# Storage of the masked near-bias tiles in the selected-block attention scores

A Trainium2 kernel in Tile, reviewed for correctness before it was run.

## The reference

~~~python
import math
import jax, jax.numpy as jnp
from jax import lax
import numpy as np
D_MODEL = 1024
BATCH = 1
SEQ = 1024
DEPTH = 1
GDN_HEADS = 4
GDN_DK = 128
GDN_DV = 128
GDN_CONV = 4
GDN_CHUNK = 64
MLSTM_HEADS = 4
MLSTM_DK = 128
MLSTM_DV = 128
MLSTM_CHUNK = 64
NSA_HEADS = 8
NSA_GROUPS = 2
NSA_HPG = NSA_HEADS // NSA_GROUPS
NSA_DH = 64
CMP_BLOCK = 32
CMP_STRIDE = 16
SEL_BLOCK = 64
SEL_TOPN = 4
WINDOW = 512
Q_BLOCK = 128
REL_BUCKETS = 32
REL_MAX_DIST = 128
N_BRANCH = 3
BRANCH_W = 512
D_FF = -(-8 * D_MODEL // (3 * 256)) * 256
PLE_DIM = 256
EPS = 1e-6
NEG = -1e30
FORCE_SCORE = 1e4
IN_SIZES = [
    GDN_HEADS * GDN_DK, GDN_HEADS * GDN_DK, GDN_HEADS * GDN_DV, GDN_HEADS * GDN_DV, GDN_HEADS, GDN_HEADS,
    MLSTM_HEADS * MLSTM_DK, MLSTM_HEADS * MLSTM_DK, MLSTM_HEADS * MLSTM_DV, MLSTM_HEADS * MLSTM_DV, MLSTM_HEADS, MLSTM_HEADS,
    NSA_HEADS * NSA_DH] + [NSA_GROUPS * NSA_DH] * 6 + [NSA_HEADS * 3, N_BRANCH * D_MODEL]
D_IN = sum(IN_SIZES)
kernel_name = "hybrid_gdn_mlstm_nsa_block"
def rms_f32(x, g):
    xf = x.astype(jnp.float32)
    return xf * lax.rsqrt(jnp.mean(xf * xf, -1, keepdims=True) + EPS) * g.astype(jnp.float32)
def rmsnorm(x, g):
    return rms_f32(x, g).astype(x.dtype)
def l2norm(x):
    return x * lax.rsqrt(jnp.sum(x * x, -1, keepdims=True) + 1e-6)
def split_cols(y, sizes):
    return jnp.split(y, np.cumsum(sizes)[:-1].tolist(), axis=-1)
def causal_conv(x, w):
    K, C = w.shape
    return lax.conv_general_dilated(x, w[:, None, :].astype(x.dtype), window_strides=(1,),
                                    padding=[(K - 1, 0)], dimension_numbers=('NWC', 'WIO', 'NWC'),
                                    feature_group_count=C)
def to_chunks(t, L):
    Bsz, S, H, d = t.shape
    return t.reshape(Bsz, S // L, L, H, d).transpose(1, 0, 3, 2, 4)
def from_chunks(t):
    N, Bsz, H, L, d = t.shape
    return t.transpose(1, 0, 3, 2, 4).reshape(Bsz, N * L, H, d)
def rel_bucket(dist):
    max_exact = REL_BUCKETS // 2
    d = jnp.maximum(dist, 0)
    df = jnp.maximum(d, 1).astype(jnp.float32)
    large = max_exact + (jnp.log(df / max_exact) / math.log(REL_MAX_DIST / max_exact)
                         * (REL_BUCKETS - max_exact)).astype(jnp.int32)
    large = jnp.minimum(large, REL_BUCKETS - 1)
    return jnp.where(d < max_exact, d, large)
def masked_softmax(s, valid):
    s = jnp.where(valid, s.astype(jnp.float32), NEG)
    e = jnp.exp(s - jnp.max(s, -1, keepdims=True)) * valid
    return e / jnp.maximum(jnp.sum(e, -1, keepdims=True), 1e-30)
def gated_deltanet(q, k, v, z, a, b, conv_w, a_log, dt_bias, norm_w):
    dt = q.dtype
    Bsz, S, _ = q.shape
    H, dk, dv, L = GDN_HEADS, GDN_DK, GDN_DV, GDN_CHUNK
    f32 = jnp.float32
    qkv = jax.nn.silu(causal_conv(jnp.concatenate([q, k, v], -1), conv_w)).astype(f32)
    q, k, v = jnp.split(qkv, [H * dk, 2 * H * dk], axis=-1)
    q = l2norm(q.reshape(Bsz, S, H, dk)) * (dk ** -0.5)
    k = l2norm(k.reshape(Bsz, S, H, dk))
    v = v.reshape(Bsz, S, H, dv)
    beta = jax.nn.sigmoid(b.astype(f32))
    g = -jnp.exp(a_log.astype(f32)) * jax.nn.softplus(a.astype(f32) + dt_bias.astype(f32))
    qc, kc, vc = to_chunks(q, L), to_chunks(k, L), to_chunks(v, L)
    bc = to_chunks(beta[..., None], L)
    gc = jnp.cumsum(to_chunks(g[..., None], L)[..., 0], axis=-1)
    tril = jnp.tril(jnp.ones((L, L), bool))
    strict = jnp.tril(jnp.ones((L, L), bool), -1)
    diff = gc[..., :, None] - gc[..., None, :]
    decay = jnp.where(tril, jnp.exp(jnp.where(tril, diff, 0.0)), 0.0)
    kb = kc * bc
    X = jnp.where(strict, jnp.einsum('nbhid,nbhjd->nbhij', kb, kc) * decay, 0.0)
    eye = jnp.eye(L, dtype=f32)
    T = lax.linalg.triangular_solve(eye + X, jnp.broadcast_to(eye, X.shape), left_side=True,
                                    lower=True, unit_diagonal=True)
    u = T @ (vc * bc)
    w = T @ (kb * jnp.exp(gc)[..., None])
    attn = jnp.einsum('nbhid,nbhjd->nbhij', qc, kc) * decay
    def step(S_, xs):
        q_, k_, u_, w_, attn_, g_ = xs
        v_new = u_ - w_ @ S_
        o = (q_ * jnp.exp(g_)[..., None]) @ S_ + attn_ @ v_new
        gl = g_[..., -1:]
        S_ = S_ * jnp.exp(gl)[..., None] + jnp.einsum('bhld,bhle->bhde', k_ * jnp.exp(gl - g_)[..., None], v_new)
        return S_, o
    S0 = jnp.zeros((Bsz, H, dk, dv), f32)
    _, o = lax.scan(step, S0, (qc, kc, u, w, attn, gc))
    o = from_chunks(o)
    o = rms_f32(o, norm_w) * jax.nn.silu(z.reshape(Bsz, S, H, dv).astype(f32))
    return o.reshape(Bsz, S, H * dv).astype(dt)
def mlstm(q, k, v, o_pre, i_pre, f_pre, b_i, b_f, norm_w):
    dt = q.dtype
    Bsz, S, _ = q.shape
    H, dk, dv, L = MLSTM_HEADS, MLSTM_DK, MLSTM_DV, MLSTM_CHUNK
    f32 = jnp.float32
    q = q.reshape(Bsz, S, H, dk).astype(f32)
    k = k.reshape(Bsz, S, H, dk).astype(f32) * (dk ** -0.5)
    v = v.reshape(Bsz, S, H, dv).astype(f32)
    it = i_pre.astype(f32) + b_i.astype(f32)
    lf = jax.nn.log_sigmoid(f_pre.astype(f32) + b_f.astype(f32))
    qc, kc, vc = to_chunks(q, L), to_chunks(k, L), to_chunks(v, L)
    itc = to_chunks(it[..., None], L)[..., 0]
    bcum = jnp.cumsum(to_chunks(lf[..., None], L)[..., 0], axis=-1)
    tril = jnp.tril(jnp.ones((L, L), bool))
    Dm = jnp.where(tril, bcum[..., :, None] - bcum[..., None, :] + itc[..., None, :], NEG)
    dmax = jnp.max(Dm, -1)
    qk = jnp.einsum('nbhid,nbhjd->nbhij', qc, kc)
    def step(carry, xs):
        Cb, nb, m = carry
        q_, k_, v_, it_, b_, D_, dmax_, qk_ = xs
        a = b_ + m[..., None]
        mt = jnp.maximum(a, dmax_)
        Sm = jnp.exp(D_ - mt[..., None]) * qk_
        si = jnp.exp(a - mt)
        num = si[..., None] * (q_ @ Cb) + Sm @ v_
        den = si * jnp.einsum('bhld,bhd->bhl', q_, nb) + jnp.sum(Sm, -1)
        h = num / jnp.maximum(jnp.abs(den), jnp.exp(-mt))[..., None]
        bl = b_[..., -1]
        ds = bl[..., None] - b_ + it_
        m_new = jnp.maximum(bl + m, jnp.max(ds, -1))
        wk = k_ * jnp.exp(ds - m_new[..., None])[..., None]
        sc = jnp.exp(bl + m - m_new)
        Cb = sc[..., None, None] * Cb + jnp.einsum('bhld,bhle->bhde', wk, v_)
        nb = sc[..., None] * nb + jnp.sum(wk, -2)
        return (Cb, nb, m_new), h
    init = (jnp.zeros((Bsz, H, dk, dv), f32), jnp.zeros((Bsz, H, dk), f32), jnp.zeros((Bsz, H), f32))
    _, h = lax.scan(step, init, (qc, kc, vc, itc, bcum, Dm, dmax, qk))
    h = rms_f32(from_chunks(h), norm_w) * jax.nn.sigmoid(o_pre.reshape(Bsz, S, H, dv).astype(f32))
    return h.reshape(Bsz, S, H * dv).astype(dt)
def nsa(q, k_cmp, v_cmp, k_slc, v_slc, k_win, v_win, gate_pre, q_norm, k_norm, cmp_pe, w_cmp, rel_bias):
    dt = q.dtype
    Bsz, S, _ = q.shape
    H, G, hpg, dh = NSA_HEADS, NSA_GROUPS, NSA_HPG, NSA_DH
    f32 = jnp.float32
    q = rms_f32(q.reshape(Bsz, S, G, hpg, dh), q_norm) * (dh ** -0.5)
    def kv(t):
        return t.reshape(Bsz, S, G, dh).astype(f32)
    n_cmp = (S - CMP_BLOCK) // CMP_STRIDE + 1
    cmp_start = np.arange(n_cmp) * CMP_STRIDE
    cmp_end = cmp_start + CMP_BLOCK - 1
    blk_idx = cmp_start[:, None] + np.arange(CMP_BLOCK)[None]
    def compress(t, pe, w):
        blocks = t[:, blk_idx] + pe.astype(f32)[:, None, :]
        return jnp.einsum('bnlgd,lde->bnge', blocks, w.astype(f32))
    ck = rms_f32(compress(kv(k_cmp), cmp_pe[0], w_cmp[0]), k_norm[0])
    cv = compress(kv(v_cmp), cmp_pe[1], w_cmp[1])
    t_pos = np.arange(S)
    dist_c = (t_pos[:, None] - cmp_end[None]).astype(np.int32)
    valid_c = dist_c >= 0
    bias_c = rel_bias[rel_bucket(jnp.asarray(dist_c))].reshape(S, n_cmp, G, hpg).transpose(2, 3, 0, 1)
    s_c = jnp.einsum('bsgkd,bngd->bgksn', q, ck) + bias_c
    p_c = masked_softmax(s_c, valid_c)
    o_cmp = jnp.einsum('bgksn,bngd->bsgkd', p_c, cv)
    n_sel = S // SEL_BLOCK
    topn = min(SEL_TOPN, n_sel)
    sel_start = np.arange(n_sel) * SEL_BLOCK
    sel_end = sel_start + SEL_BLOCK - 1
    overlap = ((cmp_start[:, None] <= sel_end[None]) & (cmp_end[:, None] >= sel_start[None])).astype(np.float32)
    imp = jnp.einsum('bgksn,nj->bgsj', p_c, jnp.asarray(overlap))
    cur = t_pos // SEL_BLOCK
    jj = np.arange(n_sel)
    forced = (jj[None] == 0) | (jj[None] == cur[:, None])
    causal_blk = jj[None] <= cur[:, None]
    imp = jnp.where(forced, FORCE_SCORE, jnp.where(causal_blk, imp, -1.0))
    _, sel_idx = lax.top_k(imp, topn)
    ks_b = rms_f32(kv(k_slc), k_norm[1]).reshape(Bsz, n_sel, SEL_BLOCK, G, dh).transpose(0, 3, 1, 2, 4)
    vs_b = kv(v_slc).reshape(Bsz, n_sel, SEL_BLOCK, G, dh).transpose(0, 3, 1, 2, 4)
    kw_pad = jnp.pad(rms_f32(kv(k_win), k_norm[2]), ((0, 0), (WINDOW, 0), (0, 0), (0, 0)))
    vw_pad = jnp.pad(kv(v_win), ((0, 0), (WINDOW, 0), (0, 0), (0, 0)))
    nq = S // Q_BLOCK
    q_blocks = q.reshape(Bsz, nq, Q_BLOCK, G, hpg, dh).transpose(1, 0, 2, 3, 4, 5)
    idx_blocks = sel_idx.reshape(Bsz, G, nq, Q_BLOCK, topn).transpose(2, 0, 1, 3, 4)
    rb = rel_bias.reshape(REL_BUCKETS, G, hpg)
    b_ar = jnp.arange(Bsz)[:, None, None, None]
    g_ar = jnp.arange(G)[None, :, None, None]
    Lw = WINDOW + Q_BLOCK
    def block_fn(xs):
        qb, ib, c = xs
        t = c * Q_BLOCK + jnp.arange(Q_BLOCK)
        Ksel = ks_b[b_ar, g_ar, ib].reshape(Bsz, G, Q_BLOCK, topn * SEL_BLOCK, dh)
        Vsel = vs_b[b_ar, g_ar, ib].reshape(Bsz, G, Q_BLOCK, topn * SEL_BLOCK, dh)
        kpos = (ib[..., None] * SEL_BLOCK + jnp.arange(SEL_BLOCK)).reshape(Bsz, G, Q_BLOCK, topn * SEL_BLOCK)
        dist = t[None, None, :, None] - kpos
        bias = rb[rel_bucket(dist), g_ar].transpose(0, 1, 4, 2, 3)
        s = jnp.einsum('bqgkd,bgqnd->bgkqn', qb, Ksel) + bias
        p = masked_softmax(s, (dist >= 0)[:, :, None])
        o_s = jnp.einsum('bgkqn,bgqnd->bqgkd', p, Vsel)
        start = c * Q_BLOCK
        Kw = lax.dynamic_slice_in_dim(kw_pad, start, Lw, axis=1)
        Vw = lax.dynamic_slice_in_dim(vw_pad, start, Lw, axis=1)
        spos = start - WINDOW + jnp.arange(Lw)
        dw = t[:, None] - spos[None]
        valid_w = (dw >= 0) & (dw < WINDOW) & (spos[None] >= 0)
        bias_w = rel_bias[rel_bucket(dw)].reshape(Q_BLOCK, Lw, G, hpg).transpose(2, 3, 0, 1)
        s = jnp.einsum('bqgkd,bngd->bgkqn', qb, Kw) + bias_w
        p = masked_softmax(s, valid_w)
        o_w = jnp.einsum('bgkqn,bngd->bqgkd', p, Vw)
        return o_s, o_w
    o_s, o_w = lax.map(block_fn, (q_blocks, idx_blocks, jnp.arange(nq)))
    o_s = o_s.transpose(1, 0, 2, 3, 4, 5).reshape(Bsz, S, G, hpg, dh)
    o_w = o_w.transpose(1, 0, 2, 3, 4, 5).reshape(Bsz, S, G, hpg, dh)
    gates = jax.nn.sigmoid(gate_pre.astype(f32)).reshape(Bsz, S, G, hpg, 3)
    out = gates[..., 0:1] * o_cmp + gates[..., 1:2] * o_s + gates[..., 2:3] * o_w
    return out.reshape(Bsz, S, H * dh).astype(dt)
def setup_inputs(seed: int = 0) -> dict:
    key = jax.random.key(seed)
    ks = jax.random.split(key, 26)
    f32 = jnp.float32
    def nrm(k, shape, scale):
        return jax.random.normal(k, shape, f32) * scale
    def gain(k, shape):
        return 1.0 + 0.02 * jax.random.normal(k, shape, f32)
    dt_init = jnp.exp(jax.random.uniform(ks[5], (DEPTH, GDN_HEADS), f32, math.log(1e-3), math.log(1e-1)))
    return {
        "x": nrm(ks[0], (BATCH, SEQ, D_MODEL), 1.0),
        "p": nrm(ks[1], (DEPTH, BATCH, SEQ, PLE_DIM), 1.0),
        "rel_bias": nrm(ks[2], (REL_BUCKETS, NSA_HEADS), 0.3),
        "norm_mix": gain(ks[3], (DEPTH, D_MODEL)),
        "w_in": nrm(ks[4], (DEPTH, D_MODEL, D_IN), D_MODEL ** -0.5),
        "conv_w": nrm(ks[6], (DEPTH, GDN_CONV, 2 * GDN_HEADS * GDN_DK + GDN_HEADS * GDN_DV), GDN_CONV ** -0.5),
        "gdn_a_log": jnp.log(jax.random.uniform(ks[7], (DEPTH, GDN_HEADS), f32, 1.0, 16.0)),
        "gdn_dt_bias": dt_init + jnp.log(-jnp.expm1(-dt_init)),
        "gdn_norm": gain(ks[8], (DEPTH, GDN_DV)),
        "mlstm_b_i": nrm(ks[9], (DEPTH, MLSTM_HEADS), 0.1),
        "mlstm_b_f": jnp.linspace(3.0, 6.0, MLSTM_HEADS, dtype=f32)[None] + nrm(ks[10], (DEPTH, MLSTM_HEADS), 0.1),
        "mlstm_norm": gain(ks[11], (DEPTH, MLSTM_DV)),
        "nsa_q_norm": gain(ks[12], (DEPTH, NSA_DH)),
        "nsa_k_norm": gain(ks[13], (DEPTH, 3, NSA_DH)),
        "nsa_cmp_pe": nrm(ks[14], (DEPTH, 2, CMP_BLOCK, NSA_DH), 0.02),
        "nsa_w_cmp": nrm(ks[15], (DEPTH, 2, CMP_BLOCK, NSA_DH, NSA_DH), (CMP_BLOCK * NSA_DH) ** -0.5),
        "w_branch": nrm(ks[16], (DEPTH, N_BRANCH, BRANCH_W, D_MODEL), BRANCH_W ** -0.5),
        "w_out": nrm(ks[17], (DEPTH, D_MODEL, D_MODEL), D_MODEL ** -0.5),
        "norm_ffn": gain(ks[18], (DEPTH, D_MODEL)),
        "w_ffn_in": nrm(ks[19], (DEPTH, D_MODEL, 2 * D_FF), D_MODEL ** -0.5),
        "w_ffn_out": nrm(ks[20], (DEPTH, D_FF, D_MODEL), D_FF ** -0.5),
        "norm_ple": gain(ks[21], (DEPTH, D_MODEL)),
        "w_ple_gate": nrm(ks[22], (DEPTH, D_MODEL, D_MODEL), D_MODEL ** -0.5),
        "w_ple_proj": nrm(ks[23], (DEPTH, PLE_DIM, D_MODEL), PLE_DIM ** -0.5),
    }
def reference(x, p, rel_bias, norm_mix, w_in, conv_w, gdn_a_log, gdn_dt_bias, gdn_norm, mlstm_b_i, mlstm_b_f,
              mlstm_norm, nsa_q_norm, nsa_k_norm, nsa_cmp_pe, nsa_w_cmp, w_branch, w_out, norm_ffn, w_ffn_in,
              w_ffn_out, norm_ple, w_ple_gate, w_ple_proj):
    Bsz, S, D = x.shape
    h = x
    for l in range(DEPTH):
        u = rmsnorm(h, norm_mix[l])
        (aq, ak, av, az, aa, ab,
         bq, bk, bv, bo, bi, bf,
         cq, ckc, cvc, cks, cvs, ckw, cvw, cg, mg) = split_cols(u @ w_in[l], IN_SIZES)
        y_a = gated_deltanet(aq, ak, av, az, aa, ab, conv_w[l], gdn_a_log[l], gdn_dt_bias[l], gdn_norm[l])
        y_b = mlstm(bq, bk, bv, bo, bi, bf, mlstm_b_i[l], mlstm_b_f[l], mlstm_norm[l])
        y_c = nsa(cq, ckc, cvc, cks, cvs, ckw, cvw, cg, nsa_q_norm[l], nsa_k_norm[l], nsa_cmp_pe[l],
                  nsa_w_cmp[l], rel_bias)
        ys = jnp.stack([y_a, y_b, y_c], axis=2)
        br = jnp.einsum('bsnc,ncd->bsnd', ys, w_branch[l])
        gates = jax.nn.sigmoid(mg.astype(jnp.float32)).reshape(Bsz, S, N_BRANCH, D).astype(br.dtype)
        merged = jnp.sum(gates * br, axis=2)
        h = h + merged @ w_out[l]
        u = rmsnorm(h, norm_ffn[l])
        gt, up = jnp.split(u @ w_ffn_in[l], 2, axis=-1)
        h = h + (jax.nn.silu(gt) * up) @ w_ffn_out[l]
        u = rmsnorm(h, norm_ple[l])
        h = h + jax.nn.sigmoid(u @ w_ple_gate[l]) * (p[l] @ w_ple_proj[l])
    return h
_drawn_inputs = setup_inputs
def setup_inputs(seed=0):
    import zlib
    import numpy as np
    out = dict(_drawn_inputs(seed))
    spreads = {}
    factors = {'norm_mix': 3.625,
     'gdn_norm': 36.568,
     'mlstm_b_i': 200.0,
     'mlstm_norm': 64.0,
     'nsa_q_norm': 25.491,
     'nsa_k_norm': 23.418,
     'nsa_cmp_pe': 42.454,
     'norm_ffn': 12.476,
     'norm_ple': 200.0,
     'rel_bias': 22.053,
     'p': 8.0,
     'w_ple_gate': 8.0,
     'w_ple_proj': 8.0}
    for name, (base, spread) in spreads.items():
        noise = np.random.default_rng([zlib.crc32(name.encode()), seed]).standard_normal(out[name].shape)
        drawn = base * np.exp(spread * noise) if base else spread * noise
        out[name] = __import__('jax').numpy.asarray(drawn.astype(out[name].dtype))
    for name, factor in factors.items():
        out[name] = (out[name] * factor).astype(out[name].dtype)
    return out
~~~

## The kernel before

This version passed the check below.

Parts that the change does not touch are left out, as marked.

~~~python
import math
from contextlib import ExitStack, contextmanager
import numpy as np
import concourse.bass as bass
import concourse.tile as tile
from concourse import mybir
from concourse._compat import with_exitstack
from concourse.ap import AP
F32 = mybir.dt.float32
F32R = mybir.dt.float32r
I32 = mybir.dt.int32
AF = mybir.ActivationFunctionType
OP = mybir.AluOpType
AX = mybir.AxisListType
P = 128
S = 1024
D = 1024
NT = S // P
KC = D // P
DFF = 2816
NFP = DFF // 256
W_BUFS = 4, 5
NORM_LAG = 6.0
A_BUFS = {"u": 8, "x": 6, "c": 11}
B_BUFS = 10
L_BUFS = 71
ATT_RATE = 3.8
MG_ATT = 10
NORM_AT = [1, 3]
TRX_AT = [0, 0, 1, 1, 3, 3, 4, 4, 7, 8, 9, 10, 11, 12, 13, 14]
FOLLOW_AT = 12
CONST_AT = 2
WARM = 48
COMBINE_LAG = 8.0
CMP_AT = 1, 3
GATES_AHEAD = 4
X_AHEAD = 4
EPS = 1e-6
NEG = -1e30
BIG = 1e9
_CONST_COLS = {}
_SETUP_COLS = {}
# ... lines 43 to 108 left out
_MG = ([0, 1, 2], [3, 4, 5], [6, 7], [8, 9], [10, 11])
# ... lines 110 to 179 left out
_CH = {"mix": (0, 8), "ffn": (8, 8), "ple": (16, 8), "conv": (24, 48), "gdn": (72, 1), "mls": (73, 1),
# ... lines 181 to 183 left out
_HALF = range(0, 4), range(4, 8)
class Trunk:
# ... lines 186 to 203 left out
    def a4(self, name, dt=F32, tag="c"):
        return self.apool.tile([P, 1032], dt, tag=tag, name=name, bufs=A_BUFS[tag])
    def b2(self, name, dt=F32):
        return self.bpool.tile([P, 512], dt, tag="b", name=name, bufs=B_BUFS)
    def s2(self, name):
        return self.stage.tile([P, 512], F32, tag="s", name=name)
    def l2(self, name, dt=F32, pool=None):
        return (pool or self.late).tile([P, 512], dt, tag="l", name=name)
# ... lines 212 to 219 left out
    def small(self, name, shape, dt=F32, bufs=None):
        return self.spool.tile(list(shape), dt, tag=name, name=name, **({"bufs": bufs} if bufs else {}))
    def ps(self, name, tag="sd"):
        return self.psum.tile([P, 512], F32, tag=tag, name=name, bufs=self.psbufs[tag])
# ... lines 224 to 296 left out
    def in_order(self):
# ... lines 298 to 302 left out
        for i in list(emitted[n:]):
            if i.name in self.loose:
                continue
            if i.engine in last:
                self.tc.add_manual_dep(i, last[i.engine], mybir.DependencyInfo(
# ... lines 308 to 312 left out
    def run_blocks(self, blocks, rate, both=0, first=None, fetch=None):
# ... lines 314 to 321 left out
        def load(i):
            if i < n:
                self.raw[i] = []
                for q in range(4):
                    t = self.wpool.tile([P, 512], F32, tag="wraw", name="wraw", bufs=W_BUFS[0])
# ... lines 327 to 330 left out
        def halve(i):
            if i < n:
# ... lines 333 to 336 left out
                for t in parts:
                    hi = self.wpool.tile([P, 512], F32R, tag="whi", name="whi", bufs=W_BUFS[1])
                    lo = self.wpool.tile([P, 512], F32R, tag="wlo", name="wlo", bufs=W_BUFS[1])
# ... lines 340 to 416 left out
    def to_channels(self, xns, kc, gain):
# ... lines 418 to 421 left out
        t = self.upool.tile([P, 1024], F32R, tag="u", name="u") if hf else self.a4("u", F32R, "u")
# ... lines 423 to 425 left out
    def setup(self):
        nc = self.nc
        self.ident = self.cpool.tile([P, P], F32, name="ident")
        ch = self.cpool.tile([P, self.chan_d.shape[1]], F32, name="chan")
# ... lines 430 to 437 left out
    def setup2(self):
        nc = self.nc
        self.pts = [self.b2("pt") for _ in range(4)]
        for i in range(4):
            nc.sync.dma_start(self.pts[i][:, :].rearrange("p (t c) -> p t c", t=2),
# ... lines 443 to 445 left out
        c = self.c128 = self.spool.tile([P, self.c128_d.shape[1] - P], F32, name="c128")
# ... lines 447 to 469 left out
    def load_constants(self):
        nc = self.nc
        self.rowp = self.b2("rowp")
        nc.sync.dma_start(self.c128, self.c128_d[:, P:])
        nc.sync.dma_start(self.rowp[:, :260], bc(self.rowp_d, [P, 260]))
# ... lines 475 to 507 left out
    def gates_side(self):
# ... lines 509 to 512 left out
        for tt in range(NT):
            self.tr(ps[:, tt * 40:tt * 40 + 40], self.gaterows[:40, tt * P:tt * P + P])
        gm = self.b2("gm")[:, :320].rearrange("p (t c) -> p t c", c=40)
        nc.scalar.activation(gm, ps[:, :320].rearrange("p (t c) -> p t c", c=40), AF.Copy)
        yield
        z = gm[:, :, 0:8]
        tmp = self.b2("g_tmp")
        az = tmp[:, 0:64].rearrange("p (t c) -> p t c", c=8)
        nc.vector.scalar_tensor_tensor(az, z, -1.0, z, OP.mult, OP.max)
# ... lines 522 to 535 left out
        tot = sm("tot", [P, NT, 8])
        alls = self.b2("alltot")[:, :128].rearrange("p (e t c) -> p e t c", e=2, c=8)
        gl2 = tmp[:, 64:128]
        ps = self.ps("gcum")
# ... lines 540 to 566 left out
        self.tr(ps[:32, :P], s.rearrange("p t c -> p (t c)"))
        srow = self.b2("m_srow")[:32, :P]
        nc.vector.tensor_copy(srow, ps[:32, :P])
        crow = self.b2("m_crow")[:32, :P]
        for e in range(2):
            sl = slice(64 * e, 64 * e + 64)
# ... lines 573 to 580 left out
        for e in range(2):
            self.mm(ps[:, 32 * e:32 * e + 32], self.selm[:, 2 + e], cmx.rearrange("p t c -> p (t c)"))
        mt4 = self.b2("m_tmp")[:, :256].rearrange("p (n h t e) -> p n h t e", n=4, h=4, e=2)
        bl, dsm, mn, mp = (mt4[:, i] for i in range(4))
        for e in range(2):
# ... lines 586 to 625 left out
    def row_bcast(self, col, name):
        nc = self.nc
        d = self.b2(name + "_d")
        d3 = d[:, :].rearrange("p (t c) -> p t c", c=64)
        nc.gpsimd.tensor_tensor(d3, bc(self.stacki.unsqueeze(1), [P, NT, 64]),
# ... lines 631 to 676 left out
    def gdn_solve(self, h):
# ... lines 678 to 680 left out
        H = range(2)
# ... lines 682 to 720 left out
        yield
        dm = self.b2("decay")
        d3 = dm[:, :].rearrange("p (t c) -> p t c", c=64)
        nc.vector.tensor_tensor(d3, dps[:, :].rearrange("p (t c) -> p t c", c=64), c3(self.cum[:, :, h]), OP.subtract)
# ... lines 725 to 733 left out
        for hf in H:
            ps = self.ps("gram")
            for c in range(8):
# ... lines 737 to 740 left out
                self.mm(ps[pb:pb + 64, co + 64:co + 128], kc, qc)
            z = self.b2("za")[:, :].rearrange("p (t w i) -> p t w i", w=2, i=64)
            za.append(z)
            nc.vector.tensor_tensor(z, ps[:, :].rearrange("p (t w i) -> p t w i", w=2, i=64),
# ... lines 745 to 750 left out
        V, W = r3(self.b2("gV")), r3(self.b2("gW"))
# ... lines 752 to 762 left out
        for e in range(1, 6):
# ... lines 764 to 766 left out
            Q = r3(self.b2("gQ"))
# ... lines 768 to 772 left out
            if e < 5:
                ps2 = self.ps("levw")
                for c in range(16):
                    self.mm(ch(r3(ps2), c), ch(V, c), ch(Q, c))
                W2 = r3(self.b2("gW"))
                nc.vector.tensor_tensor(W2, W, r3(ps2), OP.add)
                W = W2
            V2 = r3(self.b2("gV"))
            nc.vector.tensor_tensor(V2, V, r3(ps), OP.add)
            V = V2
# ... lines 783 to 793 left out
    def gdn_scan(self, h):
# ... lines 795 to 797 left out
        H = range(2)
# ... lines 799 to 875 left out
    def mls_side(self, h):
        nc = self.nc
        st = self.ml[h]
        H = range(2)
# ... lines 880 to 886 left out
        E = self.b2("mE")
# ... lines 888 to 892 left out
        for c in range(16):
            sl = slice(64 * c, 64 * c + 64)
            self.mm(r3(ps)[64 * (c % 2):64 * (c % 2) + 64, c // 2], st["k"][:, sl], st["q"][:, sl])
        sm = self.b2("mSm")
        nc.vector.tensor_tensor(sm, ps, E, OP.mult)
        yield
# ... lines 899 to 910 left out
        C = self.small("mC", [P, 129], bufs=2)
        nc.gpsimd.memset(C, 0.0)
        num = self.a4("mnum")[:, :].rearrange("p (t c) -> p t c", c=129)
        for tt in range(NT):
            ops = self.ps("mops")
            for e in range(2):
# ... lines 917 to 920 left out
                if c < 15:
# ... lines 922 to 925 left out
                    C = C2
# ... lines 927 to 961 left out
    def nsa_blocks(self):
# ... lines 963 to 976 left out
        def kv_evac(n, i):
# ... lines 978 to 980 left out
            def f(tt, s, ps):
                sl = slice(tt * P, tt * P + P)
                nc.vector.tensor_copy(st["k" + n][:, sl], ps[:, 0:P])
                nc.scalar.activation(st["v" + n][:, sl], ps[:, P:2 * P], AF.Copy)
                sq = self.b2("nksq")[:, :P]
                nc.scalar.activation(sq, ps[:, :P], AF.Square)
                nc.vector.tensor_reduce(st["kss" + n][:, tt], sq.rearrange("p (g d) -> p g d", d=64), AX.X, OP.add)
# ... lines 988 to 1000 left out
    def nsa_tables(self):
# ... lines 1002 to 1009 left out
        for i in range(0, n, 512):
            w = min(512, n - i)
            oh = self.b2("onehot")
            nc.sync.dma_start(oh[:33, :w], self.c33_d[:, i:i + w])
            ps = self.ps("relps")
# ... lines 1015 to 1017 left out
        scr = self.dpool.tile([8, n], F32, name="relscr")
        for i in range(3):
            w = min(1024, n - 1024 * i)
            nc.sync.dma_start(scr[:, 1024 * i:1024 * i + w], vecs[i][:8, :w])
        yield
        s0 = scr[:, :]
        fl = [self.a4("relflip") for _ in range(2)]
        fc = self.a4("relflipc")
        for i in range(2):
            nc.sync.dma_start(fl[i][:, :1024].rearrange("p (h k) -> p h k", k=256),
                              AP(s0.tensor, s0.offset + 4 * i * n, [[1, P], [n, 4], [1, 256]]))
        fc3 = fc[:, :960].rearrange("p (h k) -> p h k", k=120)
        for a in range(8):
            nc.sync.dma_start(fc3[16 * a:16 * a + 16],
                              AP(s0.tensor, s0.offset + 384 + a, [[128, 16], [n, 8], [1, 120]]))
        yield
        for i in range(4):
            ps = self.ps("nearps")
            self.mm(ps, self.flip, fl[i // 2][:, (i % 2) * 512:(i % 2) * 512 + 512])
            t = self.s2("nearst")
            nc.scalar.activation(t, ps, AF.Copy)
            nc.sync.dma_start(self.tabs[:, 512 * i:512 * i + 512], t)
            self.dump("near", t, i)
        yield
        for i in range(2):
            ps = self.ps("nearps")
            self.mm(ps[:, :480], self.flip, fc[:, 480 * i:480 * i + 480])
            t = self.s2("nearst")
            nc.scalar.activation(t[:, :480], ps[:, :480], AF.Copy)
            nc.sync.dma_start(self.tabs[:, 2048 + 480 * i:2528 + 480 * i], t[:, :480])
        yield
    def nsa_load_tables(self):
        nc = self.nc
        nt = [self.a4("near") for _ in range(2)]
        ct = self.a4("cmpb", tag="x")
        for i in range(2):
            nc.sync.dma_start(nt[i][:, :1024], self.tabs[:, 1024 * i:1024 * i + 1024])
        nc.sync.dma_start(ct[:, :960], self.tabs[:, 2048:3008])
        self.near = [nt[i // 2][:, (i % 2) * 512:(i % 2) * 512 + 512] for i in range(4)]
        self.cmpb = [ct[:, 480 * i:480 * i + 480] for i in range(2)]
    def nsa_keys(self, n, i):
        nc = self.nc
        st = self.ns
        yield from self.need(("nk", n))
        ss = st["kss" + n]
        nc.vector.tensor_scalar(ss, ss, 1.0 / 64, EPS, OP.mult, OP.add)
        r = self.rsqrt(ss, "nk")
        k = st["k" + n]
        st["hh" + n], st["ll" + n] = ([self.a4("k" + w, F32R) for _ in range(2)] for w in ("hh", "ll"))
        for hf in range(2):
            k4 = k[:, hf * 512:hf * 512 + 512].rearrange("p (t g d) -> p t g d", g=2, d=64)
            nc.vector.tensor_tensor(k4, k4, bc(r[:, 4 * hf:4 * hf + 4].unsqueeze(3), [P, 4, 2, 64]), OP.mult)
            nc.vector.tensor_tensor(k4, k4, bc(self.gk[:, i].unsqueeze(1).unsqueeze(1), [P, 4, 2, 64]), OP.mult)
            yield
            hl = [self.a4("k" + w, F32R)[:, :1024].rearrange("p (t g w d) -> p t g w d", t=4, g=2, w=2)
                  for w in ("hht", "llt")]
            for w in range(2):
                nc.scalar.activation(hl[0][:, :, :, w], k4, AF.Copy)
            for w in range(2):
                nc.vector.tensor_tensor(hl[1][:, :, :, w], k4, hl[0][:, :, :, w].bitcast(F32), OP.subtract)
            yield
            for i, dst in enumerate((st["hh" + n], st["ll" + n])):
                for g in range(2):
                    ps = self.ps("khtr")
                    for q in range(4):
                        self.tr(ps[:, q * P:q * P + P], hl[i][:, q, g].rearrange("p w d -> p (w d)"))
                    nc.scalar.activation(dst[g][:, hf * 512:hf * 512 + 512], ps, AF.Copy)
                    yield
        self.flags.add(("nkT", n))
    def nsa_compress(self):
        nc = self.nc
        st = self.ns
        cv = self.small("cv", [P, 64])
        ckr = self.b2("ckr")[:, :64]
        nc.gpsimd.memset(cv, 0.0)
        nc.gpsimd.memset(ckr, 0.0)
        for i, n in enumerate("kv"):
            wt = [self.a4("wcmp")[:, :1024].rearrange("p (l e) -> p l e", e=64) for _ in range(2)]
            for q in range(2):
                nc.sync.dma_start(wt[q], self.wcmp[i].rearrange("p (l e) -> p l e", e=64)[:, 16 * q:16 * q + 16])
            yield from self.need(("nc", n))
            src = st["c" + n][:, 0:1]
            ov = lambda l0: AP(src.tensor, src.offset + l0, [src.ap[0], [1, 16], [16, 63]])
            pe = self.chan["pe"][:, 32 * i:32 * i + 32]
            kp = []
            for q in range(2):
                t = self.a4("kpe")[:, :1008].rearrange("p (l n) -> p l n", n=63)
                nc.vector.tensor_tensor(t, ov(16 * q), bc(pe[:, 16 * q:16 * q + 16].unsqueeze(2), [P, 16, 63]), OP.add)
                kp.append(t)
            yield
            dst = ckr if n == "k" else cv
            ps = self.ps("ncmp")
            for l in range(32):
                for g in range(2):
                    pp = slice(64 * g, 64 * g + 64)
                    self.mm(ps[64 * g:64 * g + 63, :64], kp[l // 16][pp, l % 16], wt[l // 16][pp, l % 16], l == 0, l == 31)
                if l % 8 == 7:
                    yield
            for g in range(2):
                nc.vector.tensor_copy(dst[64 * g:64 * g + 63], ps[64 * g:64 * g + 63, :64])
            yield
        sq = self.b2("ncsq")[:, :64]
        ss = self.small("ncss", [P, 1])
        nc.vector.tensor_tensor(sq, ckr, ckr, OP.mult)
        nc.vector.tensor_reduce(ss, sq, AX.X, OP.add)
        nc.vector.tensor_scalar(ss, ss, 1.0 / 64, EPS, OP.mult, OP.add)
        r = self.rsqrt(ss, "nc")
        nc.vector.scalar_tensor_tensor(ckr, ckr, r, self.gk[:, 0], OP.mult, OP.mult)
        hh = self.b2("nchh")[:, :2 * P].rearrange("p (g w d) -> p g w d", g=2, w=2)
        lo = self.b2("nclo")[:, :2 * P].rearrange("p (g w d) -> p g w d", g=2, w=2)
        nc.gpsimd.memset(hh, 0.0)
        nc.gpsimd.memset(lo, 0.0)
        for g in range(2):
            gp = slice(64 * g, 64 * g + 64)
            src = bc(ckr[gp].unsqueeze(1), [64, 2, 64])
            nc.vector.tensor_copy(hh[gp, g].bitcast(F32R), src)
            nc.vector.tensor_tensor(lo[gp, g, g].bitcast(F32R), ckr[gp], hh[gp, g, 0], OP.subtract)
        yield
        ps = self.ps("nctr")
        for i in range(4):
            self.tr(ps[:, P * i:P * i + P], (hh, lo)[i // 2][:, i % 2].rearrange("p w d -> p (w d)"))
        ckT = self.small("ckT", [P, 2, 2, P], F32R)
        nc.scalar.activation(ckT, ps[:, :].rearrange("p (i g n) -> p i g n", i=2, g=2), AF.Copy)
        st["ckT"], st["cv"] = ckT, cv
        self.dump("ck", ckr)
        self.dump("cv", cv)
        yield
    def nsa_side(self):
        self.ident_r = self.small("ident_r", [P, P], F32R)
        self.nc.vector.tensor_copy(self.ident_r, self.ident)
        yield from self.nsa_compress()
        yield from self.nsa_keys("s", 1)
        yield from self.nsa_keys("w", 2)
    def nsa_attend(self):
        nc, st = self.nc, self.ns
        qss = st["qss"]
        nc.vector.tensor_scalar(qss, qss, 1.0 / 64, EPS, OP.mult, OP.add)
        self.nrq = self.rsqrt(qss, "nqr")
        self.nsa_load_tables()
        tasks = []
        for qt in range(NT + 1):
            if qt < NT:
                tasks += [("w", qt, 0), ("w", qt, 1)]
            if qt > 0:
                tasks += [("s", qt - 1, 0), ("s", qt - 1, 1)]
        prev = None
        for t in tasks + [None]:
            a = self.att_scores(*t) if t else iter(())
            b = self.att_values(prev) if prev else iter(())
            cur = None
            nb = prev["nb"] + 2 if prev else 0
            done = 0
            for i in range(4):
                cur = next(a, None) or cur
                yield
                upto = -(-nb * (i + 1) // 4)
                while done < upto:
                    if next(b, 0) is None:
                        yield
                    done += 1
            prev = cur
    def att_query(self, qt):
        nc, st = self.nc, self.ns
        qt_ = self.b2("nql")
        nc.sync.dma_start(qt_, self.nq[qt])
        q = qt_[:, :].rearrange("p (h d) -> p h d", d=64)
        nc.vector.tensor_tensor(q, q, bc(self.nrq[:, qt].unsqueeze(2), [P, 8, 64]), OP.mult)
        s = self.a4("qstk", F32R)[:, :1024].rearrange("p (h w d) -> p h w d", w=2, d=64)
        for g in range(2):
            hs = slice(4 * g, 4 * g + 4)
            nc.scalar.activation(s[:, hs, g], q[:, hs], AF.Copy)
            nc.vector.tensor_tensor(s[:, hs, 1 - g], q[:, hs], s[:, hs, g].bitcast(F32), OP.subtract)
        out = []
        qT = self.a4("qT", F32R, "x")
        for g in range(2):
            ps = self.ps("qtr", "pt")
            for h in range(4):
                self.tr(ps[:, h * P:h * P + P], s[:, 4 * g + h].rearrange("p w d -> p (w d)"))
            t = qT[:, 512 * g:512 * g + 512]
            nc.scalar.activation(t, ps, AF.Copy)
            out.append(t)
        return out
    def att_scores(self, br, qt, hp):
        nc, st = self.nc, self.ns
        if br == "w" and hp == 0:
            st["qT", qt] = self.att_query(qt)
            st["pc", qt] = self.b2("pc")
            st["o", qt] = self.ps("nso", "o")
            cmp_ = self.att_cmp_scores(qt)
        k0 = max(0, qt - 4) if br == "w" else 0
        nk = (qt + 1 - k0) * P
        nearw = min(nk, 256)
        farw = nk - nearw
        nmx = 3 if farw > 512 else 2
        mx = self.small("n_mx", [P, 4, 3], bufs=3)
        if farw == 0:
            nc.gpsimd.memset(mx, -3e38)
        near = [self.near[2 * g + hp][:, :].rearrange("p (h k) -> p h k", k=256)[:, :, 256 - nearw:] for g in range(2)]
        if br == "s":
            msk = st["msk", qt]
            nb = nearw // 64
            nmt = self.a4("nearm")
            for g in range(2):
                nm = nmt[:, 512 * g:512 * g + 2 * nearw]
                nc.gpsimd.tensor_tensor(
                    nm.rearrange("p (h b c) -> p h b c", h=2, c=64), near[g].rearrange("p h (b c) -> p h b c", c=64),
                    bc(msk[:, g, 2 * qt + 2 - nb:2 * qt + 2].unsqueeze(1).unsqueeze(3), [P, 2, nb, 64]), OP.add)
                near[g] = nm.rearrange("p (h k) -> p h k", h=2)
        cut = 0 if farw <= 256 else min(farw, 512)
        pts = []
        sm = self.small("n_sum", [P, 2, 2], bufs=3)
        ng = self.small("n_ng", [P, 4], bufs=3)
        gate = self.cg[:, qt].rearrange("p (g h i) -> p g h i", g=2, i=3)[:, :, 2 * hp:2 * hp + 2, 2 if br == "w" else 1]
        for n in range(4):
            g, h = n // 2, 2 * hp + n % 2
            q = st["qT", qt][g][:, h * P:h * P + P]
            def scores(dst, cs):
                self.mm(dst, q, st["hh" + br][g][:, cs], True, False)
                self.mm(dst, q, st["ll" + br][g][:, cs], False, True)
            pt = self.a4("P", tag="u")
            pts.append(pt)
            ks = k0 * P
            if cut:
                sp = self.ps("S", "S")
                scores(sp[:, :cut], slice(ks, ks + cut))
            sp2 = self.ps("S", "S")
            scores(sp2[:, :nk - cut], slice(ks + cut, ks + nk))
            def far(src, a, b, i):
                if br == "w":
                    bias = self.far[:, 384 - farw:384] if qt < 4 else self.far
                    nc.vector.tensor_tensor_reduce(pt[:, a:b], src, bias, 1.0, -3e38, OP.add, OP.max,
                                                   mx[:, n, i:i + 1])
                else:
                    nb_ = (b - a) // 64
                    nc.vector.tensor_tensor_reduce(
                        pt[:, a:b].rearrange("p (b c) -> p b c", c=64), src.rearrange("p (b c) -> p b c", c=64),
                        bc(msk[:, g, a // 64:b // 64].unsqueeze(2), [P, nb_, 64]), 1.0, -3e38, OP.add, OP.max,
                        mx[:, n, i:i + 1])
            if cut:
                far(sp[:, :cut], 0, cut, 0)
            if farw > cut:
                far(sp2[:, :farw - cut], cut, farw, 2 if cut else 0)
            nc.vector.tensor_tensor_reduce(pt[:, farw:nk], sp2[:, farw - cut:nk - cut], near[g][:, n % 2], 1.0, -3e38,
                                           OP.add, OP.max, mx[:, n, 1:2])
            if n % 2 == 1:
                ns = slice(n - 1, n + 1)
                nc.vector.tensor_reduce(ng[:, ns], mx[:, ns, :nmx], AX.X, OP.max, negate=True)
                for i in (n - 1, n):
                    nc.scalar.activation(pts[i][:, :nk], pts[i][:, :nk], AF.Exp, bias=ng[:, i:i + 1],
                                         accum_out=sm[:, g, i % 2:i % 2 + 1])
                nc.vector.tensor_scalar(sm[:, g], sm[:, g], 1e-30, None, OP.max)
                nc.vector.reciprocal(sm[:, g], sm[:, g])
                nc.vector.tensor_tensor(sm[:, g], sm[:, g], gate[:, g], OP.mult)
                for i in (n - 1, n):
                    nc.vector.tensor_scalar(pts[i][:, :nk], pts[i][:, :nk], sm[:, g, i % 2:i % 2 + 1], None, OP.mult)
            if br == "w" and hp == 0 and n in CMP_AT:
                next(cmp_)
            if n < 3:
                yield None
        if br == "w" and hp == 1:
            self.att_compressed(qt)
        yield {"br": br, "qt": qt, "hp": hp, "k0": k0, "nb": nk // P, "pts": pts}
    def att_cmp_scores(self, qt):
        nc, st = self.nc, self.ns
        ps = self.ps("cst", "pt")
        for g in range(2):
            q = st["qT", qt][g]
            self.mm(ps, st["ckT"][:, 0, g], q, g == 0, False)
            self.mm(ps, st["ckT"][:, 1, g], q, False, g == 1)
        t = self.b2("PT")
        nc.scalar.activation(t, ps, AF.Copy)
        yield
        ps = self.four_tr(t, "cstr", "pt")
        pc = st["pc", qt][:, :].rearrange("p (h g n) -> p h g n", h=4, g=2)
        for g in range(2):
            cb = self.cmpb[g][:, :480].rearrange("p (h m) -> p h m", m=120)[:, :, 56 - 8 * qt:120 - 8 * qt]
            nc.vector.tensor_tensor(pc[:, :, g], ps[:, :].rearrange("p (h g n) -> p h g n", h=4, g=2)[:, :, g], cb, OP.add)
        mx = st["cmx"] = self.small("n_cmx", [P, 8], bufs=2)
        nc.vector.tensor_reduce(mx, st["pc", qt][:, :].rearrange("p (h n) -> p h n", n=64), AX.X, OP.max)
        nc.vector.tensor_scalar(mx, mx, -1e20, None, OP.max)
        yield
    def att_compressed(self, qt):
        nc, st = self.nc, self.ns
        pc = st["pc", qt]
        pc3 = pc[:, :].rearrange("p (h n) -> p h n", n=64)
        b3 = lambda ap: bc(ap.unsqueeze(2), [P, 8, 64])
        mx = st["cmx"]
        nc.vector.tensor_tensor(pc3, pc3, b3(mx), OP.subtract)
        nc.scalar.activation(pc, pc, AF.Exp)
        sm = self.small("n_csum", [P, 8], bufs=2)
        nc.vector.tensor_reduce(sm, pc3, AX.X, OP.add)
        nc.vector.tensor_scalar(sm, sm, 1e-30, None, OP.max)
        nc.vector.reciprocal(sm, sm)
        nc.vector.tensor_tensor(pc3, pc3, b3(sm), OP.mult)
        acc = self.small("n_acc", [P, 2, 80])
        nc.gpsimd.memset(acc, 0.0)
        nc.vector.tensor_reduce(acc[:, :, 1:65], pc[:, :].rearrange("p (h g n) -> p g n h", g=2, h=4), AX.X, OP.add)
        imp = self.small("n_imp", [P, 2, 20], bufs=2)
        a0 = acc[:, :, :]
        win = AP(a0.tensor, a0.offset, [a0.ap[0], [80, 2], [4, 16], [1, 5]])
        nc.vector.tensor_reduce(imp[:, :, 0:16], win, AX.X, OP.add)
        ia = self.impa.rearrange("p (t j) -> p t j", j=16)[:, qt]
        ib = self.impb.rearrange("p (t j) -> p t j", j=16)[:, qt]
        nc.vector.tensor_tensor(imp[:, :, 0:16], imp[:, :, 0:16], bc(ia.unsqueeze(1), [P, 2, 16]), OP.mult)
        nc.vector.tensor_tensor(imp[:, :, 0:16], imp[:, :, 0:16], bc(ib.unsqueeze(1), [P, 2, 16]), OP.add)
        self.tc.keep_in_program_order(
            nc.vector.tensor_copy(imp[:, :, 16:20], bc(self.sent.unsqueeze(1), [P, 2, 4])))
        top = self.small("n_top", [P, 2, 8], bufs=2)
        rep = self.small("n_rep", [P, 2, 20], bufs=2)
        for g in range(2):
            nc.vector.max(top[:, g], imp[:, g, 0:16])
        nc.vector.tensor_copy(top[:, :, 4:8], bc(self.sent.unsqueeze(1), [P, 2, 4]))
        for g in range(2):
            nc.vector.match_replace(rep[:, g], top[:, g], imp[:, g], BIG)
        msk = self.small("n_msk", [P, 2, 16], bufs=2)
        nc.vector.tensor_scalar(msk, rep[:, :, 0:16], BIG, -NEG, OP.is_equal, OP.mult)
        nc.vector.tensor_scalar(msk, msk, NEG, None, OP.add)
        st["msk", qt] = msk
        gate = self.cg[:, qt].rearrange("p (g h i) -> p h g i", g=2, i=3)[:, :, :, 0]
        pc4 = pc[:, :].rearrange("p (h g n) -> p h g n", h=4, g=2)
        nc.gpsimd.tensor_tensor(pc4, pc4, bc(gate.unsqueeze(3), [P, 4, 2, 64]), OP.mult)
        if qt == 5:
            self.dump("imp", imp)
            self.dump("msk", msk)
    def att_values(self, t):
        nc, st = self.nc, self.ns
        br, qt, hp, k0, pts = t["br"], t["qt"], t["hp"], t["k0"], t["pts"]
        o = st["o", qt]
        cols = slice(256 * hp, 256 * hp + 256)
        v = st["v" + br]
        nb = t["nb"]
        pend = None
        for kb in range(nb + 1):
            if kb < nb:
                ps = self.ps("ptr", "pt")
                for n in range(4):
                    self.tr(ps[:, n * P:n * P + P], pts[n][:, kb * P:kb * P + P])
                pt = self.b2("PT")
                if kb % 2 == 1:
                    nc.vector.tensor_copy(pt, ps)
                else:
                    nc.scalar.activation(pt, ps, AF.Copy)
            if pend is not None:
                b, pt_ = pend
                for g in range(2):
                    vv = v[:, (k0 + b) * P + 64 * g:(k0 + b) * P + 64 * g + 64]
                    self.mm(o[64 * g:64 * g + 64, cols], vv, pt_[:, 256 * g:256 * g + 256],
                            br == "w" and hp == 0 and b == 0, False)
            pend = (kb, pt) if kb < nb else None
            yield
        if br == "s":
            pc = st["pc", qt]
            ps = self.ps("ctr", "pt")
            for n in range(2):
                h = 2 * hp + n
                self.tr(ps[:, n * P:n * P + P], pc[:, h * P:h * P + P])
            ct = self.b2("PT")
            nc.vector.tensor_copy(ct[:, :256], ps[:, :256])
            for g in range(2):
                gp = slice(64 * g, 64 * g + 64)
                self.mm(o[gp, cols], st["cv"][gp], ct[gp, :256], False, hp == 1)
        if br == "s" and hp == 1:
            yo = self.s2("yo")
            nc.scalar.activation(yo, o, AF.Copy)
            nc.sync.dma_start(self.yc[:, :, qt * P:qt * P + P].rearrange("k p t -> p k t"),
                              yo[:, :].rearrange("p (k t) -> p k t", t=P))
            self.dump("yc", yo, qt)
    def mg_block(self, b, half):
        nc = self.nc
        def evac(ct, hf, ps):
            t = self.s2("mg") if b < MG_ATT or half == 0 else self.l2("mg")
            nc.scalar.activation(t, ps, AF.Tanh, scale=0.5)
            i = 2 * b + ct
            nc.sync.dma_start(self.mg[i, :, hf * 512:hf * 512 + 512], t)
        return (self.chan_block(self.u, evac, hfs=(half,)), ("mg", b))
    def load_y(self, src, scale, first):
        nc = self.nc
        res = {}
        for hf in range(2):
            for kk in range(4):
                t = self.l2("yld")
                dma = nc.sync.dma_start(t, src[kk, :, hf * 512:hf * 512 + 512])
                if first:
                    self.tc.keep_in_program_order(dma)
                hi, lo = self.l2("yhi", F32R), self.l2("ylo", F32R)
                self.split(hi, lo, t, scale)
                res[kk, hf] = (hi, lo)
        return res
    def branch_blocks(self):
        nc = self.nc
        nrm = self.small("ynorm", [P, 2])
        nc.vector.tensor_scalar(nrm[:, 0:1], self.chan["gdn"], 0.5, None, OP.mult)
        nc.vector.tensor_scalar(nrm[:, 1:2], self.chan["mls"], 0.5, None, OP.mult)
        acc, self.merged = {}, {}
        blocks = []
        ys = {}
        def load(br):
            ys[br] = self.load_y((self.ya, self.yb, self.yc)[br], nrm[:, br:br + 1] if br < 2 else None, br == 0)
        def load_gate(n):
            t = self.l2("mgld")
            nc.sync.dma_start(t, self.mg[n[0], :, n[1] * 512:n[1] * 512 + 512])
            return t
        gate = self.ahead([(d, hf) for d in range(24) for hf in range(2)], GATES_AHEAD, load_gate)
        def gen_for(br, half):
# ... lines 1422 to 1513 left out
    def ffn_combine(self, k):
        nc = self.nc
        B = lambda k, hf: self.u2["ffn", k, hf]
# ... lines 1517 to 1636 left out
    def ple_proj_block(self):
        nc = self.nc
        pT = {}
        def prep(hf):
            for k in range(2):
                ps = self.ps("ptr")
                for q in range(4):
                    o = (q % 2) * 256 + k * P
                    self.tr(ps[:, q * P:q * P + P], self.pts[2 * hf + q // 2][:, o:o + P])
                pT[k, hf] = hi, lo = self.b2("pThi", F32R), self.b2("pTlo", F32R)
                self.split(hi, lo, ps)
        def gen(wb):
# ... lines 1649 to 1703 left out
    def build(self, stages="ABCNRF"):
        nc, tc = self.nc, self.tc
        self.gd, self.ml, self.ns = {}, {}, {}
        self.cpool = self.ctx.enter_context(tc.tile_pool(name="const", bufs=1))
        self.dpool = self.ctx.enter_context(tc.tile_pool(name="scratch", bufs=1, space=bass.MemoryType.DRAM))
        self.wpool = self.ctx.enter_context(tc.tile_pool(name="weights", bufs=1))
        right = ExitStack()
        self.upool = right.enter_context(tc.tile_pool(name="u1", bufs=KC, side="right"))
        def change():
            right.close()
            self.late2 = self.ctx.enter_context(tc.tile_pool(name="late2", bufs=2 * KC, side="right"))
        self.change_pools = change
        dt = self.dpool
        self.ya = dt.tile([4, P, S], F32, name="ya")
        self.yb = dt.tile([4, P, S], F32, name="yb")
        self.pp = dt.tile([NT, P, D], F32, name="pps")
        self.yc = dt.tile([4, P, S], F32, name="yc")
        self.nq = dt.tile([NT, P, 512], F32, name="nqs")
        self.tabs = dt.tile([P, 3008], F32, name="tabs")
        self.mg = dt.tile([24, P, S], F32, name="mgs")
        MS = bass.MemoryType.PSUM
        with tc.tile_pool(name="small", bufs=1) as self.spool, tc.tile_pool(name="mix", bufs=1) as self.apool, \
                tc.tile_pool(name="halves", bufs=1) as self.bpool, tc.tile_pool(name="stage", bufs=2) as self.stage:
            self.setup()
            with tc.tile_pool(name="ps1", bufs=1, space=MS) as self.psum:
# ... lines 1729 to 1752 left out
            with tc.tile_pool(name="ps2", bufs=1, space=MS) as self.psum:
# ... lines 1754 to 1757 left out
        with tc.tile_pool(name="small2", bufs=1) as self.spool, tc.tile_pool(name="late", bufs=L_BUFS) as self.late, \
                tc.tile_pool(name="ps3", bufs=1, space=MS) as self.psum:
# ... lines 1760 to 1765 left out
def kernel(**inputs):
# ... lines 1767 to 1771 left out
    for k, a in arrays.items():
        args[k[3:-5]] = nc.dram_tensor(k, a.shape, mybir.dt.from_np(a.dtype), kind="ExternalInput").ap()
    args["out"] = nc.dram_tensor("out_0_dram", (S, D), F32, kind="ExternalOutput").ap()
# ... lines 1775 to 1779 left out
~~~

## The change

In the selected branch the near relative bias is combined with the block mask once per KV group, and the four heads' score reductions then read the result. The change keeps these two masked biases in half-width tiles of the "b" tag, one per group, and no longer in one full-width tile of the "c" tag. The keys and near tables already hold most of the eleven "c" slots for the whole attention phase. Taking the masked bias out lets the query stack `qstk` be prepared without waiting for it.

~~~diff
--- before.py
+++ after.py
@@ -1215,11 +1215,10 @@
         near = [self.near[2 * g + hp][:, :].rearrange("p (h k) -> p h k", k=256)[:, :, 256 - nearw:] for g in range(2)]
         if br == "s":
             msk = st["msk", qt]
             nb = nearw // 64
-            nmt = self.a4("nearm")
             for g in range(2):
-                nm = nmt[:, 512 * g:512 * g + 2 * nearw]
+                nm = self.b2("nearm")[:, :2 * nearw]
                 nc.gpsimd.tensor_tensor(
                     nm.rearrange("p (h b c) -> p h b c", h=2, c=64), near[g].rearrange("p h (b c) -> p h b c", c=64),
                     bc(msk[:, g, 2 * qt + 2 - nb:2 * qt + 2].unsqueeze(1).unsqueeze(3), [P, 2, nb, 64]), OP.add)
                 near[g] = nm.rearrange("p (h k) -> p h k", h=2)
~~~

## The check

The check is the build for the chip, then a run in the instruction-level simulator with its race detector on. The run must end, and the outputs must be finite and agree with the reference within bounds. The ways it can end:

A. it passes
B. a data race: two accesses to the same memory (SBUF, PSUM or DRAM) that nothing orders, a PSUM bank conflict among them
C. a semaphore race: a wait that different increments can meet, or an increment or clear that is not ordered with a wait and can change what the wait sees
D. deadlock or hang: instructions wait on each other for ever, whether the build finds the cycle, the simulator stops, or the run times out
E. NaN or inf turns up in an output or on the way
F. wrong values: finite, but they differ from the reference by more than the check allows
G. a read of memory that was never written or still holds another tile's data, or an access out of bounds
H. the build refuses the kernel: no space, an operand or instruction that the hardware rules do not allow, or a check of the builder such as low-precision accumulation
I. the chip stops the program with an error

## The review, before the run

**Shapes and indices.** `b2` gives `[P, 512]` in F32. `nearw = min(nk, 256)`, so `[:, :2 * nearw]` is at most 512 columns, and 256 columns at qt = 0. The rearrange into `(h b c)` with h = 2, c = 64 and nb = nearw // 64 is the same as before. The later `near[g] = nm.rearrange("p (h k) -> p h k", h=2)` covers exactly the columns written, so nothing unwritten is read.

**Writer, readers, order.** GpSimd writes each `nm`. Vector reads it in the `tensor_tensor_reduce` with `near[g][:, n % 2]`, at n = 0, 1 for g = 0 and n = 2, 3 for g = 1. Tile tracks both sides, including reuse of a slot last held by `PT` (read by TensorE) or `nql` (written by DMA). Each group now has its own tile, so the old shared tile's halves no longer share one lifetime. All GpSimd operands are in SBUF, as the Trainium skill's PSUM page requires.

**"c" slots (11).** Keys `hh` and `ll` for branches s and w hold 8, and `near` holds 2. That leaves one, previously shared by `qstk` and `nearm`. Removing a user can only relax this tag.

**"b" slots (10).** This is the risk: if more than ten tiles are live in program order, the build may find a deadlock. The trips run w(q+1,0), w(q+1,1), s(q,0), s(q,1), w(q+2,0).
- `pc[q]` is first written in the second stage of `att_cmp_scores` in w(q,0). It is last read by the `ctr` transposes in the values of (s,q,1), which run beside w(q+2,0). Two are live during s tasks and three at the end of w(q+2,0).
- `PT` in `att_values` has at most two live: the new one and `pend`.
- `PT` in `att_cmp_scores` adds one between n = 1 and n = 3.
- `nql` is dead once `qstk` is written, before the first yield.
- `nearm` adds two from the start of an s task. The first dies after n = 1 and the second after n = 3.

The peak in w(q+2,0) is five: two `pc`, one compressed `PT` and two value `PT`, or later three `pc` and two `PT`. An s task peaked at 2 + 2 = 4 before and now reaches 2 + 2 + 2 = 6. Both `nearm` tiles of (s,q,0) are fully read before (s,q,1) writes its own, so they do not accumulate. The tag's attention peak rises from 5 to 6, which leaves four slots for longer-lived tiles.

**Longer-lived "b" tiles.** `rowp` and `gm` may survive as views, for two at most. The four `pts` are the ones to fear: with `rowp` they would make 5 + 6 = 11. `setup2` loads `pts` early, while the constants wait for `CONST_AT = 2`, which fits the PLE projection running first. If both halves of that block are prepared together, it needs eight "b" slots itself: after `prep(0)` two `pts` and four `pT` are live, and `prep(1)` adds four, the last two only after the two `pts` are fully read. It could not then coexist with the live tiles of attention in the version that passed. The call site is not shown, so this is an inference.

**Ordering of claims.** Tiles of one tag are claimed in code order, and the manual edges in `in_order` appear to follow emission order. With at most about eight live of ten, the earliest unfinished instruction can always get its slot. The GpSimd write may wait for a `PT` release, but that release depends only on earlier instructions.

**PSUM and semaphores.** No PSUM tile, bank, accumulation flag or DMA changes. Tile generates all the waits, and no hand-written counts are involved.

**Numerics.** The same add with the same operands is read by the same reductions. NEG plus a bias stays finite.

**Least trust:** the number of "b" tiles still held when attention starts, because the lines that would settle it are left out.

Chances: A 91%, B 1%, C 0.5%, D 5%, E 0.5%, F 0.5%, G 0.5%, H 0.8%, I 0.2%.

Forecast: A.

## The result

The version passed the check.

## An earlier try

An earlier version of this change deadlocked:

~~~text
DeadlockException: Deadlock detected!
Tile n_mx_9529 (needed by I-9530, InstMemset from kernel.py::1214) is waiting for a slot of tag 'n_mx' (without tag= or offset=, a tile's tag is its name) of pool 'small' (bufs=3); all of that tag's slots are held by n_mx_9280, n_mx_9343, n_mx_9447.
Tile n_acc_9606 (needed by I-9607, InstMemset from kernel.py::1313) is waiting for a slot of tag 'n_acc' (without tag= or offset=, a tile's tag is its name) of pool 'small' (bufs=1); all of that tag's slots are held by n_acc_9405.
Tile whi_188 (needed by I-190, InstActivation from kernel.py::340) is waiting for a slot of tag 'whi' (without tag= or offset=, a tile's tag is its name) of pool 'weights' (bufs=3); all of that tag's slots are held by whi_176, whi_180, whi_184.
Tile ptr_276 (needed by I-277, InstMatmult from kernel.py::203) is waiting for a slot of tag 'sd' of pool 'ps1' (bufs=3); all of that tag's slots are held by ptr_249, ptr_258, ptr_267.
Tile wraw_196 (needed by I-197, InstDMACopy from kernel.py::327) is waiting for a slot of tag 'wraw' (without tag= or offset=, a tile's tag is its name) of pool 'weights' (bufs=3); all of that tag's slots are held by wraw_119, wraw_192, wraw_194.
[cut]
~~~

From that version to this one:

~~~diff
--- before.py
+++ after.py
@@ -13,21 +13,21 @@
 OP = mybir.AluOpType
 AX = mybir.AxisListType
 P = 128
 S = 1024
 D = 1024
 NT = S // P
 KC = D // P
 DFF = 2816
 NFP = DFF // 256
-W_BUFS = 3, 3
+W_BUFS = 4, 5
 NORM_LAG = 6.0
-A_BUFS = {"u": 8, "x": 6, "c": 13}
+A_BUFS = {"u": 8, "x": 6, "c": 11}
 B_BUFS = 10
 L_BUFS = 71
 ATT_RATE = 3.8
 MG_ATT = 10
 NORM_AT = [1, 3]
 TRX_AT = [0, 0, 1, 1, 3, 3, 4, 4, 7, 8, 9, 10, 11, 12, 13, 14]
 FOLLOW_AT = 12
 CONST_AT = 2
 WARM = 48
@@ -1210,21 +1210,20 @@
         farw = nk - nearw
         nmx = 3 if farw > 512 else 2
         mx = self.small("n_mx", [P, 4, 3], bufs=3)
         if farw == 0:
             nc.gpsimd.memset(mx, -3e38)
         near = [self.near[2 * g + hp][:, :].rearrange("p (h k) -> p h k", k=256)[:, :, 256 - nearw:] for g in range(2)]
         if br == "s":
             msk = st["msk", qt]
             nb = nearw // 64
-            nmt = self.a4("nearm")
             for g in range(2):
-                nm = nmt[:, 512 * g:512 * g + 2 * nearw]
+                nm = self.b2("nearm")[:, :2 * nearw]
                 nc.gpsimd.tensor_tensor(
                     nm.rearrange("p (h b c) -> p h b c", h=2, c=64), near[g].rearrange("p h (b c) -> p h b c", c=64),
                     bc(msk[:, g, 2 * qt + 2 - nb:2 * qt + 2].unsqueeze(1).unsqueeze(3), [P, 2, nb, 64]), OP.add)
                 near[g] = nm.rearrange("p (h k) -> p h k", h=2)
         cut = 0 if farw <= 256 else min(farw, 512)
         pts = []
         sm = self.small("n_sum", [P, 2, 2], bufs=3)
         ng = self.small("n_ng", [P, 4], bufs=3)
         gate = self.cg[:, qt].rearrange("p (g h i) -> p g h i", g=2, i=3)[:, :, 2 * hp:2 * hp + 2, 2 if br == "w" else 1]
~~~

## Why

**What the runs decide.** Three versions are shown. The earlier try had `W_BUFS = 3, 3`, thirteen "c" slots and `nmt = self.a4("nearm")`, and it deadlocked. The kernel before has `W_BUFS = 4, 5`, eleven "c" slots and the same `nmt` line, and it passed. This version differs from that one only in `nearm`, and it passed too. So moving `nearm` did not cure the deadlock: the cure already lay in the slot counts.

**The deadlock, in code order.** By tile number, whi_176, whi_180 and whi_184 come first, then the waiter whi_188.
- `load` makes four `wraw` pieces per block (`for q in range(4)`), and `halve` makes one `whi` per piece.
- If `in_order` keeps each engine in emission order here, the fourth split, which finds no slot, holds back the later work on its engine, and none of three `whi` slots comes free before the fourth is written.
- wraw_119 precedes whi_188 and wraw_196 follows it. A raw piece held until its split runs would block the next load.

The matmul loops and the lines that fill `parts` in `halve` are left out, so this is an inference.

The `n_mx` and `n_acc` lines look like consequences. The order of numbers (two `n_mx`, `n_acc_9405`, two `n_mx`, `n_acc_9606`) fits tasks w(0,0), w(0,1), w(1,0), w(1,1), with `att_compressed` closing each pair. The waiter n_mx_9529 is then the fourth task. Its memset reads nothing, and the earlier holders wait for reductions that have not run.

**"b" slots.** Ten slots serve this tag. In an s task there are at most two `pc`, two value `PT` and now two `nearm`, so six. In w(q+2,0) the count is at most five. Both `nearm` tiles are last read by the reductions of the same task (`near[g][:, n % 2]`), before the next s task writes its own. Had the tiles been read in `att_values`, which runs beside the next task, two s tasks would have overlapped and two more slots been held (not run).

**"c" slots.** `hh` and `ll` for two branches hold eight and `near` two. In the attention code shown, the eleventh now serves `qstk` alone.

**Extents.** `nearw = min(nk, 256)` keeps `[:, :2 * nearw]` within 512 columns. Keeping the old slice `512 * g` on a half-width tile would have put group 1 outside it (not run).

**Order and values.** GpSimd writes each `nm` and Vector reads it. Tile derives that wait and the wait for a reused slot. `n_msk` has `bufs=2`: `msk[q]` and `msk[q+1]` are both live in the s tasks of q, and the third is written only at the end of w(q+2,1). The add and its operands are unchanged.

**Space.** Neither a slot count nor a slot size changes.

**Not settled.** No run separates the two `W_BUFS` numbers from the "c" count, and the tool message is cut. How many `pts` or other long-lived "b" tiles remain during attention is not shown; the pass says only that the total was workable. No timing is shown, so the benefit is open too.

## On a chip

No chip run is shown, so correctness there rests only on the simulator. The Trainium skill's page on SBUF says GpSimd shares a port pair with VectorE and that the loser of that lock blocks fully; how much the two mask adds per task cost beside VectorE work is therefore open, but that concerns time and not values.

## The review in hindsight

The forecast was right. What decided it was counting live "b" tiles task by task, "4 before and now reaches 2 + 2 + 2 = 6", together with the note that both `nearm` tiles of one s task are fully read before the next task writes its own. The split of the "c" tag into eight, two and one was right as well.

One step was weaker than it looks. "With at most about eight live of ten" gives a number that the printed code does not settle: the attention tiles came to six, and the rest was an estimate of two views. The argument that `pts` could not still be live depended on a call site that is left out, and the review said so and named it the place of least trust. The pass shows that the total was workable; it does not show whether any `pts` were still live.

## What to carry to other kernels

When a tile moves from one tag to another, recount both tags at the point where most tiles are live, including long-lived tiles from other phases, and find the last reader of the moved tile. Check that the new slot width covers the largest slice and that offsets into the old, wider tile are gone. When a deadlock message names several tags, compare versions that passed before crediting a cure: here the version with the old `nearm` line already passed with other slot counts. Waiters whose first write is a memset without inputs may be consequences and not the root.
